# A change to a kernel

A Trainium2 kernel in Tile. Each change is traced through the code before it is run; then its result is given, and at the end why.

## The inputs

From the reference program:

~~~python
D_MODEL = 1024
BATCH = 1
SEQ = 1024
DEPTH = 1
DEC_BATCH = 8
DEC_SEQ = 4
PAST_LEN = 8192
PAGE_SIZE = 128
D_A = D_MODEL
HEAD_A = 64
N_HEADS_A = D_A // HEAD_A
DECAY_LORA = 64
ICLR_LORA = 64
GATE_LORA = 128
RWKV_COLS = 3 * D_A + DECAY_LORA + ICLR_LORA + GATE_LORA
GN_EPS = HEAD_A * 1e-5
D_LRU = D_MODEL
LRU_BLOCKS = 16
LRU_BS = D_LRU // LRU_BLOCKS
CONV_W = 4
LRU_C = 8.0
N_IN = RWKV_COLS + 2 * D_LRU + 2 * D_MODEL
D_FF = ((8 * D_MODEL // 3 + 255) // 256) * 256
ALPHA = (2.0 * DEPTH) ** 0.25
BETA = (8.0 * DEPTH) ** -0.25
LN_EPS = 1e-5
kernel_name = "rwkv7_rglru_gated_hybrid_step"
~~~

The reference program's inputs, by name, type and shape:

~~~text
x_prompt: float32 [1, 1024, 1024]
x_sample: float32 [8, 4, 1024]
state_shift: float32 [1, 8, 1024]
state_wkv: float32 [1, 8, 16, 64, 64]
state_conv: float32 [1, 8, 3, 1024]
state_lru: float32 [1, 8, 1024]
w_in: float32 [1, 1024, 7424]
tmix_mu: float32 [1, 3328]
w0: float32 [1, 1024]
w2_decay: float32 [1, 64, 1024]
a0: float32 [1, 1024]
a2_iclr: float32 [1, 64, 1024]
g2_gate: float32 [1, 128, 1024]
k_k: float32 [1, 1024]
k_a: float32 [1, 1024]
r_k: float32 [1, 16, 64]
lnx_g: float32 [1, 1024]
lnx_b: float32 [1, 1024]
conv_w: float32 [1, 4, 1024]
conv_b: float32 [1, 1024]
lru_wa: float32 [1, 16, 64, 64]
lru_ba: float32 [1, 16, 64]
lru_wi: float32 [1, 16, 64, 64]
lru_bi: float32 [1, 16, 64]
lru_lambda: float32 [1, 1024]
w_o: float32 [1, 1024, 1024]
ln1_g: float32 [1, 1024]
ln1_b: float32 [1, 1024]
w_ffn_gate: float32 [1, 1024, 2816]
w_ffn_up: float32 [1, 1024, 2816]
w_ffn_down: float32 [1, 2816, 1024]
ln2_g: float32 [1, 1024]
ln2_b: float32 [1, 1024]
~~~

## The kernel

This version passes the check below. Parts that the changes do not touch are left out, as marked.

~~~python
import math
from contextlib import ExitStack
import concourse.bass as bass
import concourse.tile as tile
from concourse import mybir
from concourse._compat import with_exitstack
F32 = mybir.dt.float32
F32R = mybir.dt.float32r
I32 = mybir.dt.int32
AF = mybir.ActivationFunctionType
OP = mybir.AluOpType
AX = mybir.AxisListType.X
PSUM = bass.MemoryType.PSUM
DRAM = bass.MemoryType.DRAM
ALPHA = 2.0 ** 0.25
GN_EPS = 64e-5
LN_EPS = 1e-5
DMA_OUT_IN = 7.0
DECAY_SCALE = -0.5 * math.exp(-0.5)
SH, SO, ZO, PO, W = 20, 28, 60, 64, 576
J_R, J_K, J_V, J_LW, J_LG, J_XB, J_GB, J_GA, J_GATEB = 0, 8, 16, 24, 25, 26, 34, 42, 50
(V_W0, V_A0, V_KK, V_KA, V_RK, V_LXG, V_LXB, V_CW0, V_CW1, V_CW2, V_CW3, V_CB, V_BA, V_BI,
 V_LAM, V_L1G, V_L1B) = range(17)
(D_W0H, D_A0H, D_KKH, D_NKK, D_KAH, D_KAQ, D_BAH, D_BIH, D_SP4, D_NSP4) = range(10)
C_ID, C_MP, C_SCAN, C_MS, C_MX, C_MB, C_SEL, C_BONES, C_N = 0, 128, 256, 768, 832, 1344, 1352, 1354, 1482
class Free:
    def __init__(self, tiles):
        self.free = list(tiles)
    def get(self):
        return self.free.pop(0)
    def put(self, *ts):
        self.free.extend(ts)
class Task:
    def __init__(self, gen, prio, ready):
        self.gen, self.prio, self.ready = gen, prio, ready
        self.base = ready
        self.pe = 0.0
class Ticker:
    BACKLOG = 1.0
    def __init__(self):
        self.tasks = []
        self.t = {"PE": 0.0, "ACT": 0.0, "DVE": 0.0}
        self.main = self.cur = Task(None, 0, 0.0)
        self.flags = set()
    def op(self, e, cost):
        c = self.cur
        at = max(self.t[e], c.base, 0.0 if e == "PE" else c.pe)
        if c is self.main and e != "PE":
            at = max(at, self.t["PE"])
        self.t[e] = at + cost
        if e == "PE":
            c.pe = self.t[e] + 0.1
        c.ready = max(c.ready, self.t[e] + 0.08)
    def add(self, gen, prio=1):
        self.tasks.append(Task(gen, prio, self.t["PE"]))
        self.tasks.sort(key=lambda x: x.prio)
    def tick(self):
        ran = False
        prev = self.cur
        for task in list(self.tasks):
            now = self.t["PE"]
            if task.ready > now + 0.1:
                continue
            if task.prio > 0 and max(self.t["ACT"], self.t["DVE"]) > now + self.BACKLOG:
                continue
            self.cur = task
# ... lines 67 to 76 left out
    def idle(self):
        if not self.tick() and self.tasks:
            self.t["PE"] = max(self.t["PE"] + 0.1, min(x.ready for x in self.tasks))
        else:
            self.t["PE"] += 0.05
    def wait(self, *names):
        n = 0
        while not all(x in self.flags for x in names):
            self.idle()
            n += 1
            assert n < 100000, names
    def drain(self):
        n = 0
        while self.tasks:
            self.idle()
            n += 1
            assert n < 100000
@with_exitstack
def tile_hybrid_step(ctx: ExitStack, tc: tile.TileContext, I, O):
    nc = tc.nc
    act, dve, pe, pool, sp = nc.scalar, nc.vector, nc.tensor, nc.gpsimd, nc.sync
    ctx.enter_context(tc.manual_schedule())
    keep = ctx.enter_context(tc.tile_pool(name="keep", bufs=1))
    dram = ctx.enter_context(tc.tile_pool(name="dram", bufs=1, space=DRAM))
    psp = ctx.enter_context(tc.tile_pool(name="psp", bufs=1, space=PSUM))
    banks = [psp.tile([128, 512], F32, name=f"bank{i}") for i in range(8)]
    mgd = dram.tile([8, 128, 1056], F32, name="mgd")
    def size(ap):
        n = 1
        for d in ap.shape[1:]:
            n *= d
        return n
    def A(out, in_, func=AF.Copy, scale=1.0, bias=0.0):
        aps = (not isinstance(scale, float)) + (not isinstance(bias, float))
        tk.op("ACT", 0.093 * (1 + aps) + size(out) / 1200.0)
        return act.activation(out, in_, func, bias=bias, scale=scale)
    def dcost(out, fast=False):
        tk.op("DVE", 0.07 + size(out) / (1920.0 if fast else 960.0))
    def TT(out, a, b, op):
        dcost(out)
        return dve.tensor_tensor(out, a, b, op=op)
    def STT(out, a, s, b, op0, op1):
        dcost(out)
        return dve.scalar_tensor_tensor(out, a, s, b, op0=op0, op1=op1)
    def TS(out, a, s0, s1=None, op0=OP.mult, op1=None):
        dcost(out, True)
        if op1 is None:
            return dve.tensor_scalar(out, a, s0, None, op0=op0)
        return dve.tensor_scalar(out, a, s0, s1, op0=op0, op1=op1)
    def TC(out, a):
        dcost(out)
        return dve.tensor_copy(out, a)
    def RED(out, a):
        dcost(a)
        return dve.tensor_reduce(out, a, op=OP.add, axis=AX)
    def SCAN(out, a, b, init):
        dcost(out)
        return dve.tensor_tensor_scan(out, a, b, init, op0=OP.mult, op1=OP.add)
    def MM(out, lhsT, rhs, start, stop, **kw):
        m, n = lhsT.shape[1], size(rhs)
        tk.op("PE", max(n, 0.8 * m) / 2400.0 if lhsT.dtype == F32R else 4 * max(m, n) / 2400.0)
        return pe.matmul(out, lhsT, rhs, start=start, stop=stop, **kw)
    def TR(out, in_, idn):
        tk.op("PE", 0.107)
        return pe.transpose(out, in_, idn)
    tk = Ticker()
    tick, F = tk.tick, tk.flags
    cst = keep.tile([128, C_N], F32, name="cst")
    sp.dma_start(cst, I["cst"])
    ident = cst[:, C_ID:C_ID + 128]
    class Weights:
        def __init__(self, p, srcs, nraw=2, nsplit=2):
            self.srcs = srcs
            self.raw = [p.tile([128, 8, 128], F32, name=f"wraw{i}") for i in range(nraw)]
            self.h = [p.tile([128, 8, 128], F32R, name=f"wh{i}") for i in range(nsplit)]
            self.l = [p.tile([128, 8, 128], F32R, name=f"wl{i}") for i in range(nsplit)]
            self.nl = 0
            self.parts = 0
            self.fill(0)
        def fill(self, upto):
            while self.nl < len(self.srcs) and self.nl < upto + len(self.raw):
                src, nk = self.srcs[self.nl]
                pool.dma_start(self.raw[self.nl % len(self.raw)][:, :nk], src)
                self.nl += 1
        PARTS = 2
        def split_part(self):
# ... lines 163 to 171 left out
            TT(l, raw, h.bitcast(F32), OP.subtract)
            self.ready = tk.t["DVE"]
            self.parts += 1
            if self.parts % self.PARTS == 0:
                self.fill(self.parts // self.PARTS)
        def get(self, j):
            while self.parts < self.PARTS * (j + 1):
                self.split_part()
            tk.t["PE"] = max(tk.t["PE"], self.ready)
            return self.h[j % len(self.h)], self.l[j % len(self.l)]
        def ahead(self, j, done):
            part = self.parts - self.PARTS * (j + 1)
            if part < self.PARTS and done >= (part + 0.5) / (self.PARTS + 1):
                self.split_part()
    with ExitStack() as zctx:
        zp = zctx.enter_context(tc.tile_pool(name="z", bufs=1))
        def T(name, shape, dt=F32):
            return zp.tile(shape, dt, name=name)
# ... lines 190 to 192 left out
            for pr in range(4):
                for j in (J_R, J_K, J_V, J_XB, J_GB, J_GA, J_GATEB):
                    order += [j + 2 * pr, j + 2 * pr + 1]
        wst = Weights(zp, [(I["win"][j], 8) for j in order])
        mu = T("mu", [128, 26])
        omu = T("omu", [128, 26])
        vec = T("vec", [128, 17, 8])
        dv = T("dv", [128, 10, 8])
        sp.dma_start(mu, I["mu"])
        sp.dma_start(vec, I["vecs"])
        xh = T("xh", [128, 8, 556], F32R)
        xl = T("xl", [128, 8, 556], F32R)
        temps = Free([T(f"t{i}", [128, W]) for i in range(8)])
        def load_x(p):
            src, c0 = (I["xA"], 0) if p == 0 else (I["xB"], 44)
            for k in range(8):
                t = temps.get()
                sp.dma_start(t[:, c0:556], src[:, k])
                A(xh[:, k, c0:556], t[:, c0:556])
                TT(xl[:, k, c0:556], t[:, c0:556], xh[:, k, c0:556].bitcast(F32), OP.subtract)
                temps.put(t)
        load_x(0)
        def derive():
            TS(omu, mu, -1.0, 1.0, op0=OP.mult, op1=OP.add)
            for d, v, s, b in ((D_W0H, V_W0, 0.5, 0.0), (D_A0H, V_A0, 0.5, 0.0), (D_KKH, V_KK, 0.5, 0.0),
# ... lines 218 to 220 left out
            lam = vec[:, V_LAM]
            s0, s1, s2, s3 = [T(f"sm{i}", [128, 8]) for i in range(4)]
            TS(s0, lam, -1.0, None, op0=OP.mult)
            TT(s0, s0, lam, OP.min)
            A(s1, s0, AF.Exp)
            TS(s0, s1, 2.0, None, op0=OP.add)
            dve.reciprocal(s2, s0)
            TT(s0, s1, s2, OP.mult)
            TT(s1, s0, s0, OP.mult)
            TS(s2, s1, 1.0 / 17, 1.0 / 15, op0=OP.mult, op1=OP.add)
            for n in (13, 11, 9, 7, 5, 3, 1):
                TT(s2, s2, s1, OP.mult)
                TS(s2, s2, 1.0 / n, None, op0=OP.add)
            TT(s2, s2, s0, OP.mult)
            TS(s3, lam, -1.0, 0.0, op0=OP.mult, op1=OP.max)
            TS(s2, s2, 2.0, None, op0=OP.mult)
            TT(s2, s2, s3, OP.add)
            TS(dv[:, D_SP4], s2, 4.0, None, op0=OP.mult)
            TS(dv[:, D_NSP4], s2, -4.0, None, op0=OP.mult)
        derive()
        def V(v, q):
            return vec[:, v, q:q + 1]
        def D(d, q):
            return dv[:, d, q:q + 1]
        zrs = Free([T(f"zr{i}", [128, W]) for i in range(2)])
        zlast = T("zlast", [128, 26])
        wa = T("wa", [128, W])
        sgs = [T(f"sg{i}", [128, W]) for i in range(2)]
        rz, kz = T("rz", [128, 2, W]), T("kz", [128, 2, W])
        vzs = [T(f"vz{i}", [128, 2, W]) for i in range(1)]
        rkk = T("rkk", [128, 2, W])
        ge, ta = T("ge", [128, 2, W]), T("ta", [128, 2, W])
        pp = T("pp", [128, 8 * 65 + 40])
        arm = T("arm", [128, 2, 8, 2, 2, 64])
        bk = T("bk", [128, 2, 8, 2, 64])
        rb = T("rb", [128, 2, 8, 64])
        nz = T("nz", [128, 2, 8, 64])
        tdv = T("tdv", [128, 2, 8, 32])
        pc = T("pc", [128, 2, 8])
        pcs = T("pcs", [128, 2, 8])
        bn, bt = T("bn", [128, 32, 32]), T("bt", [128, 32, 32])
        btmp = T("btmp", [128, 256])
        n2 = T("n2", [128, 32])
        sus = [T(f"su{i}", [128, 2, 2, 2, 64]) for i in range(3)]
        xss = [T(f"xs{i}", [128, 2, 64]) for i in range(1)]
        sps = [T(f"sp{i}", [128, 2, 64]) for i in range(1)]
        bkh = [T(f"bkh{i}", [128, 2, 2, 64]) for i in range(2)]
        bkt = [T(f"bkt{i}", [128, 2, 128]) for i in range(2)]
        ybs = Free([T(f"yb{i}", [128, 8, 64]) for i in range(2)])
        y1s = Free([T(f"y1_{i}", [128, 2, 256]) for i in range(2)])
        gss = Free([T(f"gs{i}", [128, 3, 8]) for i in range(4)])
        sst = T("sst", [128, 8, 64])
        xcar, hcar = T("xcar", [128, 8, 3]), T("hcar", [128, 8])
        las = [T(f"la{i}", [128, 2, 2, 128]) for i in range(2)]
        lws = [T(f"lw{i}", [128, 2, 2, 128]) for i in range(2)]
        ars, bks = T("ars", [128, 2, 2, 32]), T("bks", [128, 2, 2, 32])
        scs = T("scs", [128, 2, 64])
        zs = T("zs", [128, 2, 32])
        s0t = T("s0t", [128, 2, 8, 64])
        arx = T("arx", [128, 8, 64])
        v4 = T("v4", [128, 4, 32])
        bks2 = T("bks2", [128, 2, 64])
        bkts = T("bkts", [128, 64])
        uvs = T("uvs", [128, 64])
        xsm = T("xsm", [128, 64])
        ysm = T("ysm", [128, 2, 64])
        h0s = T("h0s", [128, 8, 8])
        scrN = dram.tile([68, 1024], F32, name="scrN")
        scrZ = dram.tile([68, 1024], F32, name="scrZ")
        scrT = dram.tile([64, 1024], F32, name="scrT")
        ssd = dram.tile([2, 2, 2, 8, 32], F32, name="ssd")
        sss = dram.tile([2, 2, 32], F32, name="sss")
        maskP = cst[:, C_MP:C_MP + 128]
        scanm = cst[:, C_SCAN:C_SCAN + 512]
        maskS = cst[:, C_MS:C_MS + 64]
        maskX = cst[:, C_MX:C_MX + 512].rearrange("p (b t) -> p b t", b=8)
        maskB = cst[:, C_MB:C_MB + 8]
        sel = cst[:, C_SEL:C_SEL + 2]
        bones = cst[:, C_BONES:C_BONES + 128]
        dve.memset(pp, 1.0)
        for v in vzs:
            dve.memset(v[:, :, 0:SO], 0.0)
        for s in range(2):
            pool.memset(rkk[:, s], 0.0)
        sp.dma_start(h0s, I["h0"])
        G = Free([banks[0], banks[1]])
        Bk = Free([banks[2], banks[3], banks[4]])
        bank_m, bank_c, bank_y = banks[5], banks[6], banks[7]
        units = [(p, pr) for p in range(2) for pr in range(4)]
        SLOT = 4
        def gemm_tile(idx, p, j, consume):
            wh, wl = wst.get(idx)
            rw = j < 26
            pieces = ((0 if rw else 8, 300), (300, 556)) if p == 0 else ((44, 556),)
            slot = SLOT if p == 0 else 3
            for pi, (c0, c1) in enumerate(pieces):
                ps = G.get()
                n = 0
                for k in range(8):
                    for a, b in ((wh, xh), (wh, xl), (wl, xh)):
                        MM(ps[:, :c1 - c0], a[:, k], b[:, k, c0:c1], start=n == 0, stop=n == 23)
                        n += 1
                        if n % slot == 0:
                            wst.ahead(idx, (24 * pi + n) / (24 * len(pieces)))
                            tick()
                consume(c0 + SH, c1 + SH, ps, pi == len(pieces) - 1)
                G.put(ps)
        def rwkv_consume(p, j, dst, done=None):
            state = {}
            def f(t0, t1, ps, last):
                if not state:
                    state["zr"] = zrs.get()
                zr = state["zr"]
                n = t1 - t0
                A(zr[:, t0:t1], ps[:, :n])
                d0 = max(t0, SO)
                A(dst[:, d0:t1], ps[:, d0 - t0:n], AF.Copy, scale=omu[:, j:j + 1])
                if last:
                    if p == 1:
                        A(zr[:, PO - 1:PO], zlast[:, j:j + 1])
                    STT(dst[:, PO:W], zr[:, PO - 1:W - 1], mu[:, j:j + 1], dst[:, PO:W], OP.mult, OP.add)
                    if p == 0:
                        STT(dst[:, SO:ZO], zr[:, SO - 8:ZO - 8], mu[:, j:j + 1], dst[:, SO:ZO], OP.mult, OP.add)
                        A(zlast[:, j:j + 1], zr[:, W - 1:W])
                    zrs.put(zr)
                    if done:
                        done()
            return f
        def evac(dst, func=AF.Copy, scale=1.0, done=None):
            def f(t0, t1, ps, last):
                A(dst[:, t0:t1], ps[:, :t1 - t0], func, scale=scale)
                if last and done:
                    done()
            return f
        def span(p):
            return slice(SO if p == 0 else PO, W)
        def pieces(p):
            return ((SO, 320), (320, W)) if p == 0 else ((PO, W),)
        def bg_mm(p, lhsT, rhs, use):
            for t0, t1 in pieces(p):
                while not Bk.free:
                    yield
                ps = Bk.get()
                MM(ps[:lhsT.shape[1], :t1 - t0], lhsT, rhs[:, t0:t1], start=True, stop=True)
                yield
                use(t0, t1, ps)
                Bk.put(ps)
            yield
        def get_temp():
            while not temps.free:
                yield
            return temps.get()
        def wkv(u):
            p, pr = units[u]
            sl = span(p)
            la, vz = las[u % 2], vzs[0]
            for i in range(2):
                while (u, "rk", i) not in F:
                    yield
                q = 2 * pr + i
                r, k = rz[:, i], kz[:, i]
                t1 = yield from get_temp()
                yield from bg_mm(p, la[0:64, i, 0], wa[0:64],
                                 lambda a, b, ps: A(t1[:, a:b], ps[:, :b - a], AF.Tanh, 0.5, D(D_W0H, q)))
                A(t1[:, sl], t1[:, sl], AF.Copy, DECAY_SCALE, DECAY_SCALE)
                SCAN(t1[:, PO:W], scanm, t1[:, PO:W], 0.0)
                if p == 0:
                    for t in range(1, 4):
                        c = SO + 8 * t
                        TT(t1[:, c:c + 8], t1[:, c:c + 8], t1[:, c - 8:c], OP.add)
                yield
                t4 = yield from get_temp()
                yield from bg_mm(p, la[64:128, i, 0], wa[64:128],
                                 lambda a, b, ps: A(t4[:, a:b], ps[:, :b - a], AF.Tanh, 0.5, D(D_A0H, q)))
                ppp = pp[:, 0:520].rearrange("p (c t) -> p c t", t=65)
# ... lines 396 to 400 left out
                yield
                t5 = yield from get_temp()
                A(t5[:, sl], t4[:, sl], AF.Identity, D(D_KAH, q), D(D_KAQ, q))
                t6 = yield from get_temp()
                A(t6[:, sl], k[:, sl], AF.Square, V(V_KK, q))
                TT(t5[:, sl], t5[:, sl], k[:, sl], OP.mult)
                yield
                if i == 0:
                    while u > 0 and not ((u - 1, "chain") in F and (u - 1, "samp") in F and (u - 1, "fin") in F):
                        yield
                A(pc[:, i], ppp[:, :, 64])
# ... lines 412 to 419 left out
                if p == 0:
                    TT(bks[:, i, 1], t5[:, SO:ZO], t1[:, SO:ZO], OP.mult)
                yield
                yield from bg_mm(p, sel, t6, lambda a, b, ps: A(t5[0:2, a:b], ps[0:2, :b - a]))
                for f in range(2):
                    sp.dma_start(ssd[:, f, i], t5[0:2, PO:W].rearrange("h (c f t) -> h f c t", f=2, t=32)[:, f])
# ... lines 426 to 490 left out
            def part(g):
                f = g % 2
                return nz[32 * g:32 * g + 32, :, :, 32 * f:32 * f + 32].rearrange("p i c t -> p (i c) t")
# ... lines 494 to 567 left out
            def ahead(c):
                if c >= 0:
                    for i in range(2):
                        TS(bkh[c % 2][:, i], bk[:, i, c], pc[:, i, c:c + 1], None, op0=OP.mult)
                m = 128 if c < 7 else 64
                for i in range(2):
                    TR(mv[0:m, i], vz[:, i, PO + 64 * c:PO + 64 * c + m], ident)
                if c >= 0:
                    for i in range(2):
                        TR(mv[:, 2 + i], bkh[c % 2][:, i].rearrange("p a t -> p (a t)"), ident)
            def ahead_evac(c):
                if c >= 0:
                    A(sus[c % 3][0:64, :, :, 1, :],
                      mv[0:64, 0:2, None, 64:128].to_broadcast([64, 2, 2, 64]))
                if c < 7:
                    A(sus[(c + 1) % 3][64:128, :, :, 0, :],
                      mv[64:128, 0:2, None, 0:64].to_broadcast([64, 2, 2, 64]))
                if c >= 0:
                    A(bkt[c % 2], mv[:, 2:4])
# ... lines 587 to 603 left out
            def rbu(c, h):
                hb = slice(64 * h, 64 * h + 64)
                par = slice(64 * (c % 2), 64 * (c % 2) + 64)
                for i in range(2):
                    MM(yv[par, (c // 2) % 2, i, h], rb[hb, i, c], sus[c % 3][hb, i, 1, h],
                              start=False, stop=True, skip_group_check=True)
            def y_done(c):
                rbu(c, 1)
                if c % 4 == 3:
                    while not ybs.free:
                        yield
                    yb = ybs.get()
                    A(yb, bank_y.rearrange("p (g v) -> p g v", v=64))
                    tk.add(finish(u, c // 4, yb), 2)
            for c in range(8):
# ... lines 619 to 626 left out
                if c:
                    yield from y_done(c - 1)
                for i in range(2):
                    for h in range(2):
                        MM(yv[par, slot, i, h], arm[:, i, c, h, 1], su[:, i, 0, h],
                                  start=c % 4 < 2 and i == 0 and h == 0, stop=False, skip_group_check=True)
                for h in range(2):
                    hb = slice(64 * h, 64 * h + 64)
                    TT(spt[hb], su[hb, :, 0, h], pc[hb, :, c:c + 1].to_broadcast([64, 2, 64]), OP.mult)
                yield
                for h in range(2):
# ... lines 638 to 640 left out
                A(su[0:64, :, 1, 0], cu[0:64])
                TC(su[64:128, :, 1, 1], cu[64:128])
                yield
                rbu(c, 0)
# ... lines 645 to 656 left out
                yield
            TR(bank_c[0:64, 0:128], sst[:, 2 * pr], ident)
            yield from y_done(7)
            if p == 1:
                for i in range(2):
                    pool.dma_start(O["wkv_p"][2 * pr + i], sst[:, 2 * pr + i])
            F.add((u, "chain"))
        def group_norm(y, ng):
            g3 = gss.get()
            s, v, t = [g3[:, x, 0:ng] for x in range(3)]
            bc = [128, ng, 64]
            RED(s, y)
            TS(s, s, 1.0 / 64, None, op0=OP.mult)
            TT(y, y, s.rearrange("p (g o) -> p g o", o=1).to_broadcast(bc), OP.subtract)
            sq = yield from get_temp()
            sqv = sq[:, 0:64 * ng].rearrange("p (g v) -> p g v", v=64)
            A(sqv, y, AF.Square)
            yield
            RED(v, sqv)
            temps.put(sq)
            TS(v, v, 1.0 / 64, GN_EPS, op0=OP.mult, op1=OP.add)
            TS(s.bitcast(I32), v.bitcast(I32), 1, None, op0=OP.logical_shift_right)
            TS(s.bitcast(I32), s.bitcast(I32), -1.0, float(0x5F3759DF), op0=OP.mult, op1=OP.add)
            for _ in range(3):
                TT(t, s, s, OP.mult)
                TT(t, t, v, OP.mult)
                TS(t, t, -0.5, 1.5, op0=OP.mult, op1=OP.add)
                TT(s, s, t, OP.mult)
            TT(y, y, s.rearrange("p (g o) -> p g o", o=1).to_broadcast(bc), OP.mult)
            gss.put(g3)
            yield
        def gate_out(u, y1, c0, n):
            p, pr = units[u]
            la, vz, sg = las[u % 2], vzs[0], sgs[p]
            cs = slice(c0, c0 + n)
            while not Bk.free:
                yield
            pbo = Bk.get()
            bo = pbo[:, 0:2 * n].rearrange("p (i t) -> p i t", i=2)
            for i in range(2):
                MM(bo[:, i], bones, rkk[:, i, cs], start=True, stop=True)
            yield
            tb = yield from get_temp()
            bv = tb[:, 0:2 * n].rearrange("p (i t) -> p i t", i=2)
            TT(bv, bo, vz[:, :, cs], OP.mult)
            TT(y1, y1, bv, OP.add)
            temps.put(tb)
            for i in range(2):
                MM(bo[:, i], la[:, i, 1], sg[:, cs], start=True, stop=True)
            yield
            TT(y1, y1, bo, OP.mult)
            Bk.put(pbo)
            while (u, "p2") not in F:
                yield
            STT(y1, ta[:, :, cs], 1.0, y1, OP.add, OP.mult)
            TT(y1, y1, ge[:, :, cs], OP.add)
            o = 1024 if c0 == SO else 512 * p + c0 - PO
            for i in range(2):
                pool.dma_start(mgd[2 * pr + i, :, o:o + n], y1[:, i])
            yield
        def finish(u, cg, yb):
            p, pr = units[u]
            yield from group_norm(yb, 8)
            while not (Bk.free and y1s.free):
                yield
            ps, y1 = Bk.get(), y1s.get()
            yv = yb.rearrange("p (s i h) v -> p s i (h v)", s=2, i=2)
            pv = ps.rearrange("p (i s t) -> p i s t", i=2, s=2)
            for i in range(2):
                for s in range(2):
                    TR(pv[:, i, s], yv[:, s, i], ident)
            yield
            for i in range(2):
                q = 2 * pr + i
                A(y1[:, i], ps[:, 256 * i:256 * i + 256], AF.Identity, V(V_LXG, q), V(V_LXB, q))
            Bk.put(ps)
            ybs.put(yb)
            yield from gate_out(u, y1, PO + 256 * cg, 256)
            y1s.put(y1)
            if cg == 1:
                while p == 0 and (u, "samp") not in F:
                    yield
                F.add((u, "fin"))
        def sample(u):
            p, pr = units[u]
            vz = vzs[0]
            while (u, "v") not in F:
                yield
            while not Bk.free:
                yield
            ps = Bk.get()
            ps2 = None
            for i in range(2):
                TC(v4, vz[:, i, None, SO:ZO].to_broadcast([128, 4, 32]))
                TC(bks2, bks[:, i].rearrange("p a t -> p (a t)")[:, None, :].to_broadcast([128, 2, 64]))
                TT(arx, ars[:, i].rearrange("p a t -> p (a t)")[:, None, :].to_broadcast([128, 8, 64]), maskX, OP.mult)
                TR(ps[:, 0:128], v4.rearrange("p a t -> p (a t)"), ident)
                TR(ps[:, 128:256], bks2.rearrange("p a t -> p (a t)"), ident)
                yield
                for h in range(2):
                    b = slice(64 * h + 32, 64 * h + 64)
                    A(uvs[b], ps[b, 64 * h:64 * h + 64])
                    hb = slice(64 * h, 64 * h + 64)
                    A(bkts[hb], ps[hb, 128 + 64 * h:192 + 64 * h])
                yield
                xy = ps[:, 256:320]
                for h in range(2):
                    hb = slice(64 * h, 64 * h + 64)
                    kb = slice(64 * h + 32, 64 * h + 64)
                    for b in range(8):
                        MM(xy[hb], arx[hb, b], s0t[hb, i, b], start=b == 0, stop=False,
                                  skip_group_check=True)
                    MM(xy[hb], scs[kb, i], uvs[kb], start=False, stop=False, skip_group_check=True)
# ... lines 770 to 780 left out
                for h in range(2):
                    a, b = slice(64 * h, 64 * h + 32), slice(64 * h + 32, 64 * h + 64)
                    MM(xy[b], scs[a, i, 32:64], uvs[a], start=False, stop=True, skip_group_check=True)
                TT(arx, uvs[:, None, :].to_broadcast([128, 8, 64]),
                   maskB.rearrange("p (b o) -> p b o", o=1).to_broadcast([128, 8, 64]), OP.mult)
                A(ysm[:, i], xy)
                yield
                while not Bk.free:
                    yield
                ps2 = Bk.get()
                for h in range(2):
                    hb = slice(64 * h, 64 * h + 64)
                    MM(ps2[hb], bkts[hb], arx[hb].rearrange("p b v -> p (b v)"), start=True, stop=True)
                yield
                TT(s0t[:, i], s0t[:, i], ps2.rearrange("p (b v) -> p b v", b=8), OP.add)
                TT(s0t[:, i], s0t[:, i], pcs[:, i].rearrange("p (b o) -> p b o", o=1).to_broadcast([128, 8, 64]), OP.mult)
                Bk.put(ps2)
                pool.dma_start(O["wkv_s"][2 * pr + i], s0t[:, i].rearrange("p b v -> p (b v)"))
                yield
            yield from group_norm(ysm, 2)
            while not y1s.free:
                yield
            y1 = y1s.get()
            for i in range(2):
                for h in range(2):
                    b = slice(64 * h + 32, 64 * h + 64)
                    MM(ps[64 * h:64 * h + 64, 32 * i:32 * i + 32], ysm[b, i], ident[b, b],
                              start=True, stop=True)
            yield
            yt = y1[:, :, 0:32]
            for i in range(2):
                q = 2 * pr + i
                A(yt[:, i], ps[:, 32 * i:32 * i + 32], AF.Identity, V(V_LXG, q), V(V_LXB, q))
            Bk.put(ps)
            yield from gate_out(u, yt, SO, 32)
            y1s.put(y1)
            F.add((u, "samp"))
        def lru(u, xps):
            p, pr = units[u]
            sl = span(p)
            lw = lws[u % 2]
            av, mv, iv = [], [], []
            for i in range(2):
                q = 2 * pr + i
                xp = xps[i]
                ut = yield from get_temp()
                A(ut[:, sl], xp[:, sl], AF.Identity, V(V_CW3, q), V(V_CB, q))
                for j in range(3):
                    STT(ut[:, PO:W], xp[:, PO - 3 + j:W - 3 + j], V(V_CW0 + j, q), ut[:, PO:W], OP.mult, OP.add)
                    if p == 0:
                        o = SO - 24 + 8 * j
                        STT(ut[:, SO:ZO], xp[:, o:o + 32], V(V_CW0 + j, q), ut[:, SO:ZO], OP.mult, OP.add)
                if p == 0:
                    A(xcar[:, q], xp[:, W - 3:W])
                    pool.dma_start(O["conv_s"][:, q], xp[:, SO + 8:ZO])
                else:
                    pool.dma_start(O["conv_p"][:, q], xp[:, W - 3:W])
                temps.put(xp)
                yield
                t1 = yield from get_temp()
                yield from bg_mm(p, lw[:, i, 0], ut,
                                 lambda a, b, ps: A(t1[:, a:b], ps[:, :b - a], AF.Tanh, 0.5, D(D_BAH, q)))
                t5 = yield from get_temp()
                yield from bg_mm(p, lw[:, i, 1], ut,
                                 lambda a, b, ps: A(t5[:, a:b], ps[:, :b - a], AF.Tanh, 0.5, D(D_BIH, q)))
                t2 = yield from get_temp()
                A(t2[:, sl], t1[:, sl], AF.Exp, D(D_NSP4, q), D(D_NSP4, q))
                STT(t5[:, sl], t5[:, sl], 1.0, ut[:, sl], OP.add, OP.mult)
# ... lines 849 to 851 left out
                STT(t1[:, sl], ut[:, sl], 1.0, t1[:, sl], OP.add, OP.mult)
                temps.put(ut)
                av.append(t2), mv.append(t1), iv.append(t5)
                yield
            while (u, "gb") not in F:
                yield
            for i in range(2):
# ... lines 859 to 861 left out
            for i in range(2):
# ... lines 863 to 878 left out
                TT(ge[:, i, sl], ge[:, i, sl], m[:, sl], OP.mult)
                temps.put(a, m, b)
                yield
            F.add((u, "lru"))
        def gate_b(u, i, tb):
            p, pr = units[u]
            sl = span(p)
            while (u, "lru") not in F:
                yield
            STT(ge[:, i, sl], tb[:, sl], 1.0, ge[:, i, sl], OP.add, OP.mult)
            temps.put(tb)
            if i == 1:
                F.add((u, "p2"))
        def temp_wait():
            while not temps.free:
                tick()
            return temps.get()
        idx = 0
        for u, (p, pr) in enumerate(units):
            la, lw = las[u % 2], lws[u % 2]
            sp.dma_start(la, I["lora"][pr])
            sp.dma_start(lw, I["lruw"][pr])
            if pr == 0:
                sg = sgs[p]
                if p == 1:
                    tk.wait((u - 1, "ew"))
                    load_x(1)
                def lw_done():
                    A(wa[0:64, span(p)], wa[0:64, span(p)], AF.Tanh)
                def lg_done():
                    A(sg[:, span(p)], sg[:, span(p)], AF.Tanh, 0.5)
                    TS(sg[:, span(p)], sg[:, span(p)], 0.5, 0.5, op0=OP.mult, op1=OP.add)
                gemm_tile(idx, p, J_LW, rwkv_consume(p, J_LW, wa, lw_done))
                gemm_tile(idx + 1, p, J_LG, rwkv_consume(p, J_LG, sg, lg_done))
                idx += 2
            if u:
                tk.wait((u - 1, "ew"))
            for j, dst in ((J_R, rz), (J_K, kz)):
                for i in range(2):
                    f = (lambda i=i: F.add((u, "rk", i))) if j == J_K else None
                    gemm_tile(idx, p, j + 2 * pr + i, rwkv_consume(p, j + 2 * pr + i, dst[:, i], f))
                    idx += 1
                    if j == J_K and i == 0:
                        tk.add(wkv(u), 0)
            if u:
                tk.wait((u - 1, "fin"))
            if p == 0:
                sp.dma_start(s0t, I["s0"][pr])
            vz = vzs[0]
            for i in range(2):
                f = (lambda: F.add((u, "v"))) if i == 1 else None
                gemm_tile(idx, p, J_V + 2 * pr + i, rwkv_consume(p, J_V + 2 * pr + i, vz[:, i], f))
                idx += 1
            xps = []
            for i in range(2):
                q = 2 * pr + i
                xp = temp_wait()
                if p == 0:
                    sp.dma_start(xp[:, SO - 24:SO], I["convb"][:, q])
                else:
                    A(xp[:, PO - 3:PO], xcar[:, q])
                gemm_tile(idx, p, J_XB + q, evac(xp))
                idx += 1
                xps.append(xp)
            tk.add(lru(u, xps), 3)
            for i in range(2):
                f = (lambda: F.add((u, "gb"))) if i == 1 else None
                gemm_tile(idx, p, J_GB + 2 * pr + i, evac(ge[:, i], done=f))
                idx += 1
            for i in range(2):
                gemm_tile(idx, p, J_GA + 2 * pr + i, evac(ta[:, i], AF.Tanh, 0.5))
                idx += 1
            for i in range(2):
                tb = temp_wait()
                gemm_tile(idx, p, J_GATEB + 2 * pr + i, evac(tb, AF.Tanh, 0.5,
                                                            lambda i=i, tb=tb: tk.add(gate_b(u, i, tb), 2)))
                idx += 1
        tk.drain()
        sp.dma_start(O["lru_p"], hcar)
    G = Free([banks[0], banks[1], banks[2]])
    TP = [banks[3], banks[4], banks[5], banks[6]]
    PIECES = ((0, 384), (384, 768), (768, 1056))
    with ExitStack() as fctx:
        fp = fctx.enter_context(tc.tile_pool(name="f", bufs=1))
        hh = fp.tile([128, 8, 1056], F32R, name="hh")
        hl = fp.tile([128, 8, 1056], F32R, name="hl")
        acc = fp.tile([128, 8, 1056], F32, name="acc")
        l1 = fp.tile([128, 2, 8], F32, name="l1")
        lng = fp.tile([128, 2, 1024], F32, name="lng")
        st = [fp.tile([128, 2, 6], F32, name=f"st{i}") for i in range(2)]
        ag = [fp.tile([128, 4], F32, name=f"ag{i}") for i in range(2)]
# ... lines 970 to 973 left out
        def gemm_pieces(wh, wl, mh, ml, nk, pieces, consume, ahead=None):
            for x, pi in enumerate(pieces):
# ... lines 976 to 986 left out
                consume(pi, c0, c1, ps)
                G.put(ps)
        def blocks(pi):
            c0, c1 = PIECES[pi]
            return [(b, min(b + 128, c1)) for b in range(c0, c1, 128)]
        nstat = [0]
        def stats(pa, pb, m):
            n = nstat[0] % 2
            nstat[0] += 1
            for x, ps in enumerate((pa, pb)):
                dve.bn_stats(st[n][0:m, x], ps[0:m])
            a = ag[n]
            dve.bn_aggr(a[0:m, 0:2], st[n][0:m])
            TS(a[0:m, 2:3], a[0:m, 1:2], LN_EPS, None, op0=OP.add)
            A(a[0:m, 2:3], a[0:m, 2:3], AF.Sqrt)
            dve.reciprocal(a[0:m, 3:4], a[0:m, 2:3])
            return a
        with ExitStack() as octx:
            op_ = octx.enter_context(tc.tile_pool(name="o", bufs=1))
            woh = op_.tile([128, 8, 8, 128], F32R, name="woh")
            wol = op_.tile([128, 8, 8, 128], F32R, name="wol")
            wraw = [op_.tile([128, 8, 128], F32, name=f"woraw{i}") for i in range(2)]
# ... lines 1009 to 1013 left out
            xts = [op_.tile([128, 384], F32, name=f"xt{i}") for i in range(2)]
            yns = [op_.tile([128, 1024], F32, name=f"yn{i}") for i in range(2)]
# ... lines 1016 to 1054 left out
                    def cons(pi, c0, c1, ps, j=j):
                        xt = xts[j % 2]
                        sp.dma_start(xt[:, 0:c1 - c0], I["xT"][j, :, c0:c1])
                        STT(acc[:, j, c0:c1], xt[:, 0:c1 - c0], ALPHA, ps[:, :c1 - c0], OP.mult, OP.add)
# ... lines 1059 to 1061 left out
        with ExitStack() as hctx:
            hp = hctx.enter_context(tc.tile_pool(name="hid", bufs=1))
            SPL = (6, 6, 5, 5)
# ... lines 1065 to 1075 left out
            uh = hp.tile([128, 6, 1056], F32R, name="uh")
            ul = hp.tile([128, 6, 1056], F32R, name="ul")
            sg2 = hp.tile([128, 1056], F32, name="sg2")
            hts = [hp.tile([128, 384], F32, name=f"ht{i}") for i in range(2)]
            outs = [hp.tile([128, 1024], F32, name=f"out{i}") for i in range(2)]
            idx = 0
            def ln2(pi):
                for n, (b0, b1) in enumerate(blocks(pi)):
                    m = b1 - b0
                    pa, pb = TP[2 * (n % 2)], TP[2 * (n % 2) + 1]
                    for k in range(8):
                        TR((pa, pb)[k // 4][0:m, 128 * (k % 4):128 * (k % 4) + 128],
                                     acc[:, k, b0:b1], ident)
                    yield
                    a = stats(pa, pb, m)
# ... lines 1091 to 1098 left out
            for s, n in enumerate(SPL):
                for t in range(n):
                    def c_gate(pi, c0, c1, ps):
                        A(sg2[:, c0:c1], ps[:, :c1 - c0], AF.Silu)
                    def c_up(pi, c0, c1, ps, t=t):
                        ht = hts[pi % 2][:, 0:c1 - c0]
                        TT(ht, sg2[:, c0:c1], ps[:, :c1 - c0], OP.mult)
                        A(uh[:, t, c0:c1], ht)
                        TT(ul[:, t, c0:c1], ht, uh[:, t, c0:c1].bitcast(F32), OP.subtract)
# ... lines 1108 to 1112 left out
                for pis in (((0,), (1,), (2,)) if last else ((0, 1, 2),)):
                    for j in range(8):
                        def c_down(pi, c0, c1, ps, j=j):
                            TT(acc[:, j, c0:c1], acc[:, j, c0:c1], ps[:, :c1 - c0], OP.add)
# ... lines 1117 to 1119 left out
                    if last:
                        tk.add(ln2(pis[0]))
            tk.drain()
    sp.dma_start(O["shift"][0:1], I["xtok"][1023:1024])
    sp.dma_start(O["shift"][1:9], I["xtok"][1048:1056])
def _consts():
    import numpy as np
    c = np.zeros((128, C_N), np.float32)
    p = np.arange(128)
    c[:, C_ID:C_ID + 128] = np.eye(128)
    t = np.arange(64)
    s = (p % 64)[:, None]
    c[:, C_MP:C_MP + 64] = s < t
    c[:, C_MP + 64:C_MP + 128] = s <= t
    c[:, C_SCAN:C_SCAN + 512] = (np.arange(512) % 64) != 0
    t = np.arange(32)
    s = (p % 32)[:, None]
    same = (s % 8) == (t % 8)
    c[:, C_MS:C_MS + 32] = same & (s < t)
    c[:, C_MS + 32:C_MS + 64] = same & (s <= t)
    c[:, C_MX:C_MX + 512] = (np.arange(8)[:, None] == (np.arange(64) % 8)).reshape(1, 512)
    c[:, C_MB:C_MB + 8] = (p % 8)[:, None] == np.arange(8)
    c[:, C_SEL:C_SEL + 2] = (p // 64)[:, None] == np.arange(2)
    c[:, C_BONES:C_BONES + 128] = (p // 64)[:, None] == (p // 64)
    return c
def _layout(inputs):
    import numpy as np
    x = {k: np.asarray(v) for k, v in inputs.items()}
    f = np.ascontiguousarray
    g = lambda n: x[n][0]
    d = {}
    xp = x["x_prompt"][0]
    xs = x["x_sample"].transpose(1, 0, 2).reshape(32, 1024)
    z4 = np.zeros((4, 1024), np.float32)
    ch = lambda a: f(a.T.reshape(8, 128, -1).transpose(1, 0, 2))
    d["xA"] = ch(np.concatenate([g("state_shift"), xs, z4, xp[:512]]))
    d["xB"] = ch(xp[512:])
    d["xtok"] = f(np.concatenate([xp, xs]))
    d["xT"] = f(d["xtok"].T.reshape(8, 128, 1056))
    cols = lambda w: f(w.reshape(-1, 128, w.shape[1] // 128, 128).transpose(2, 1, 0, 3))
    d["win"] = cols(g("w_in"))
    d["wo"] = cols(g("w_o"))
    d["wgu"] = f(np.stack([cols(g("w_ffn_gate")), cols(g("w_ffn_up"))], 1))
    d["wdn"] = cols(g("w_ffn_down"))
    d["mu"] = f(g("tmix_mu").reshape(26, 128).T)
    v = [g("w0"), g("a0"), g("k_k"), g("k_a"), g("r_k").reshape(-1), g("lnx_g"), g("lnx_b"),
         *g("conv_w"), g("conv_b"), g("lru_ba").reshape(-1), g("lru_bi").reshape(-1), g("lru_lambda"),
         g("ln1_g"), g("ln1_b")]
    d["vecs"] = f(np.stack(v).reshape(17, 8, 128).transpose(2, 0, 1))
    la = np.stack([np.concatenate([g("w2_decay"), g("a2_iclr")]), g("g2_gate")])
    d["lora"] = f(la.reshape(2, 128, 4, 2, 128).transpose(2, 1, 3, 0, 4))
    lw = np.zeros((4, 128, 2, 2, 128), np.float32)
    for n, nm in enumerate(("lru_wa", "lru_wi")):
        w = g(nm).reshape(4, 2, 2, 64, 64)
        for h in range(2):
            s = slice(64 * h, 64 * h + 64)
            lw[:, s, :, n, s] = w[:, :, h].transpose(0, 2, 1, 3)
    d["lruw"] = lw
    s0 = g("state_wkv").reshape(8, 4, 2, 2, 64, 64)
    d["s0"] = f(s0.transpose(1, 3, 5, 2, 0, 4).reshape(4, 128, 2, 8, 64))
    d["convb"] = f(g("state_conv").transpose(2, 1, 0).reshape(8, 128, 24).transpose(1, 0, 2))
    d["h0"] = f(g("state_lru").T.reshape(8, 128, 8).transpose(1, 0, 2))
    d["ln2_g"], d["ln2_b"] = f(g("ln2_g")), f(g("ln2_b"))
    d["cst"] = _consts()
    return d
_OUTS = {"y": (1056, 1024), "shift": (9, 1024), "wkv_p": (8, 128, 64), "conv_p": (128, 8, 3), "lru_p": (128, 8),
         "wkv_s": (8, 128, 512), "conv_s": (128, 8, 24), "lru_s": (128, 8, 8)}
def _results(r):
    import numpy as np
    y = r["y"]
    yp = y[:1024].reshape(1, 1024, 1024)
    ys = y[1024:].reshape(4, 8, 1024).transpose(1, 0, 2)
    wp = r["wkv_p"].reshape(16, 64, 64).transpose(0, 2, 1)[None, None]
    ws = r["wkv_s"].reshape(16, 64, 8, 64).transpose(2, 0, 3, 1)[None]
    cp = r["conv_p"].transpose(2, 1, 0).reshape(1, 1, 3, 1024)
    cs = r["conv_s"].reshape(128, 8, 3, 8).transpose(3, 2, 1, 0).reshape(1, 8, 3, 1024)
    lp = r["lru_p"].T.reshape(1, 1, 1024)
    ls = r["lru_s"].transpose(2, 1, 0).reshape(1, 8, 1024)
    out = (yp, ys, r["shift"][0:1][None], wp, cp, lp, r["shift"][1:9][None], ws, cs, ls)
    return tuple(np.ascontiguousarray(o) for o in out)
def kernel(**inputs):
    import concourse.bacc as bacc
    from concourse.bass_utils import run_bass_kernel_spmd
    nc = bacc.Bacc("TRN2", target_bir_lowering=False, num_devices=1)
    arrays, I, O = {}, {}, {}
    for name, a in _layout(inputs).items():
        arrays[f"in_{name}"] = a
        I[name] = nc.dram_tensor(f"in_{name}", a.shape, mybir.dt.from_np(a.dtype), kind="ExternalInput").ap()
    for name, shape in _OUTS.items():
        O[name] = nc.dram_tensor(f"out_{name}", shape, F32, kind="ExternalOutput").ap()
# ... lines 1210 to 1214 left out
~~~

## The check

Each version is built for the chip and then run in the instruction-level simulator with its race detector on. The run must end, and the outputs must be finite and agree with the reference within bounds. A version can fail by a data race, a semaphore race, a deadlock, NaN or inf, wrong values, a read of memory that it has not written, or a refusal by the build. The simulator fills memory that was never written with NaN and refuses most reads of bytes that still belong to an earlier tile. Tile gives a tile its slot at its first write; tiles of one tag take their slots in the order in which the code first writes them, while other ready work may be reordered; a deadlock over slots is found when the kernel is built.

## Change 1, to the kernel above

~~~diff
--- before.py
+++ after.py
@@ -22,7 +22,7 @@
 (V_W0, V_A0, V_KK, V_KA, V_RK, V_LXG, V_LXB, V_CW0, V_CW1, V_CW2, V_CW3, V_CB, V_BA, V_BI,
  V_LAM, V_L1G, V_L1B) = range(17)
 (D_W0H, D_A0H, D_KKH, D_NKK, D_KAH, D_KAQ, D_BAH, D_BIH, D_SP4, D_NSP4) = range(10)
-C_ID, C_MP, C_SCAN, C_MS, C_MX, C_MB, C_SEL, C_BONES, C_N = 0, 128, 256, 768, 832, 1344, 1352, 1354, 1482
+C_ID, C_MP, C_SCAN, C_MS, C_MX, C_MB, C_SEL, C_BONES, C_N = 0, 128, 256, 768, 832, 896, 904, 906, 1034
 class Free:
     def __init__(self, tiles):
         self.free = list(tiles)
@@ -202,7 +202,7 @@
         sp.dma_start(vec, I["vecs"])
         xh = T("xh", [128, 8, 556], F32R)
         xl = T("xl", [128, 8, 556], F32R)
-        temps = Free([T(f"t{i}", [128, W]) for i in range(8)])
+        temps = Free([T(f"t{i}", [128, W]) for i in range(9)])
         def load_x(p):
             src, c0 = (I["xA"], 0) if p == 0 else (I["xB"], 44)
             for k in range(8):
@@ -247,7 +247,7 @@
         wa = T("wa", [128, W])
         sgs = [T(f"sg{i}", [128, W]) for i in range(2)]
         rz, kz = T("rz", [128, 2, W]), T("kz", [128, 2, W])
-        vzs = [T(f"vz{i}", [128, 2, W]) for i in range(1)]
+        vzs = [T(f"vz{i}", [128, 2, W]) for i in range(2)]
         rkk = T("rkk", [128, 2, W])
         ge, ta = T("ge", [128, 2, W]), T("ta", [128, 2, W])
         pp = T("pp", [128, 8 * 65 + 40])
@@ -272,14 +272,12 @@
         sst = T("sst", [128, 8, 64])
         xcar, hcar = T("xcar", [128, 8, 3]), T("hcar", [128, 8])
         las = [T(f"la{i}", [128, 2, 2, 128]) for i in range(2)]
-        lws = [T(f"lw{i}", [128, 2, 2, 128]) for i in range(2)]
+        lw = T("lw", [128, 2, 2, 128])
         ars, bks = T("ars", [128, 2, 2, 32]), T("bks", [128, 2, 2, 32])
         scs = T("scs", [128, 2, 64])
         zs = T("zs", [128, 2, 32])
         s0t = T("s0t", [128, 2, 8, 64])
-        arx = T("arx", [128, 8, 64])
         v4 = T("v4", [128, 4, 32])
-        bks2 = T("bks2", [128, 2, 64])
         bkts = T("bkts", [128, 64])
         uvs = T("uvs", [128, 64])
         xsm = T("xsm", [128, 64])
@@ -293,7 +291,7 @@
         maskP = cst[:, C_MP:C_MP + 128]
         scanm = cst[:, C_SCAN:C_SCAN + 512]
         maskS = cst[:, C_MS:C_MS + 64]
-        maskX = cst[:, C_MX:C_MX + 512].rearrange("p (b t) -> p b t", b=8)
+        maskX = cst[:, C_MX:C_MX + 64].rearrange("p (b o t) -> p b o t", b=8, o=1)
         maskB = cst[:, C_MB:C_MB + 8]
         sel = cst[:, C_SEL:C_SEL + 2]
         bones = cst[:, C_BONES:C_BONES + 128]
@@ -373,7 +371,9 @@
         def wkv(u):
             p, pr = units[u]
             sl = span(p)
-            la, vz = las[u % 2], vzs[0]
+            la, vz = las[u % 2], vzs[u % 2]
+            while u > 0 and (u - 1, "p2") not in F:
+                yield
             for i in range(2):
                 while (u, "rk", i) not in F:
                     yield
@@ -687,7 +687,7 @@
             yield
         def gate_out(u, y1, c0, n):
             p, pr = units[u]
-            la, vz, sg = las[u % 2], vzs[0], sgs[p]
+            la, vz, sg = las[u % 2], vzs[u % 2], sgs[p]
             cs = slice(c0, c0 + n)
             while not Bk.free:
                 yield
@@ -739,19 +739,23 @@
                 F.add((u, "fin"))
         def sample(u):
             p, pr = units[u]
-            vz = vzs[0]
+            vz = vzs[u % 2]
             while (u, "v") not in F:
                 yield
             while not Bk.free:
                 yield
             ps = Bk.get()
-            ps2 = None
+            ax = yield from get_temp()
+            arx = ax[:, 0:512].rearrange("p (b t) -> p b t", b=8)
             for i in range(2):
                 TC(v4, vz[:, i, None, SO:ZO].to_broadcast([128, 4, 32]))
-                TC(bks2, bks[:, i].rearrange("p a t -> p (a t)")[:, None, :].to_broadcast([128, 2, 64]))
-                TT(arx, ars[:, i].rearrange("p a t -> p (a t)")[:, None, :].to_broadcast([128, 8, 64]), maskX, OP.mult)
+                TT(arx.rearrange("p b (s t) -> p b s t", t=8),
+                   ars[:, i].rearrange("p a (s t) -> p (a s) t", t=8)[:, None].to_broadcast([128, 8, 8, 8]),
+                   maskX.to_broadcast([128, 8, 8, 8]), OP.mult)
                 TR(ps[:, 0:128], v4.rearrange("p a t -> p (a t)"), ident)
-                TR(ps[:, 128:256], bks2.rearrange("p a t -> p (a t)"), ident)
+                TC(v4.rearrange("p (c a) t -> p c (a t)", c=2),
+                   bks[:, i].rearrange("p a t -> p (a t)")[:, None, :].to_broadcast([128, 2, 64]))
+                TR(ps[:, 128:256], v4.rearrange("p a t -> p (a t)"), ident)
                 yield
                 for h in range(2):
                     b = slice(64 * h + 32, 64 * h + 64)
@@ -797,6 +801,7 @@
                 Bk.put(ps2)
                 pool.dma_start(O["wkv_s"][2 * pr + i], s0t[:, i].rearrange("p b v -> p (b v)"))
                 yield
+            temps.put(ax)
             yield from group_norm(ysm, 2)
             while not y1s.free:
                 yield
@@ -818,7 +823,8 @@
         def lru(u, xps):
             p, pr = units[u]
             sl = span(p)
-            lw = lws[u % 2]
+            while (u, "ew") not in F:
+                yield
             av, mv, iv = [], [], []
             for i in range(2):
                 q = 2 * pr + i
@@ -895,9 +901,7 @@
             return temps.get()
         idx = 0
         for u, (p, pr) in enumerate(units):
-            la, lw = las[u % 2], lws[u % 2]
-            sp.dma_start(la, I["lora"][pr])
-            sp.dma_start(lw, I["lruw"][pr])
+            sp.dma_start(las[u % 2], I["lora"][pr])
             if pr == 0:
                 sg = sgs[p]
                 if p == 1:
@@ -920,15 +924,14 @@
                     idx += 1
                     if j == J_K and i == 0:
                         tk.add(wkv(u), 0)
-            if u:
-                tk.wait((u - 1, "fin"))
-            if p == 0:
-                sp.dma_start(s0t, I["s0"][pr])
-            vz = vzs[0]
+            vz = vzs[u % 2]
             for i in range(2):
                 f = (lambda: F.add((u, "v"))) if i == 1 else None
                 gemm_tile(idx, p, J_V + 2 * pr + i, rwkv_consume(p, J_V + 2 * pr + i, vz[:, i], f))
                 idx += 1
+            if u:
+                tk.wait((u - 1, "p2"))
+            sp.dma_start(lw, I["lruw"][pr])
             xps = []
             for i in range(2):
                 q = 2 * pr + i
@@ -941,6 +944,10 @@
                 idx += 1
                 xps.append(xp)
             tk.add(lru(u, xps), 3)
+            if u:
+                tk.wait((u - 1, "fin"))
+            if p == 0:
+                sp.dma_start(s0t, I["s0"][pr])
             for i in range(2):
                 f = (lambda: F.add((u, "gb"))) if i == 1 else None
                 gemm_tile(idx, p, J_GB + 2 * pr + i, evac(ge[:, i], done=f))
@@ -1137,7 +1144,7 @@
     same = (s % 8) == (t % 8)
     c[:, C_MS:C_MS + 32] = same & (s < t)
     c[:, C_MS + 32:C_MS + 64] = same & (s <= t)
-    c[:, C_MX:C_MX + 512] = (np.arange(8)[:, None] == (np.arange(64) % 8)).reshape(1, 512)
+    c[:, C_MX:C_MX + 64] = np.eye(8).reshape(1, 64)
     c[:, C_MB:C_MB + 8] = (p % 8)[:, None] == np.arange(8)
     c[:, C_SEL:C_SEL + 2] = (p // 64)[:, None] == np.arange(2)
     c[:, C_BONES:C_BONES + 128] = (p // 64)[:, None] == (p // 64)
~~~

### Trace

1. The diff in order, without judgement.
 - Constants: `C_MB, C_SEL, C_BONES, C_N` become 896, 904, 906, 1034; `cst` shrinks.
 - `temps` goes from 8 to 9, `vzs` from 1 to 2. `lws` (2 tiles) becomes one `lw`. `arx` and `bks2` are removed.
 - `maskX` becomes `[128,8,1,8]`; `_consts` writes `np.eye(8)`.
 - `wkv` uses `vzs[u % 2]` and first waits for `(u-1,"p2")`; `gate_out` and `sample` use `vzs[u % 2]`.
 - `sample` borrows a temp `ax` for `arx`, and `v4` serves both transposes.
 - `lru` waits for `(u,"ew")`.
 - Main: `lw` is loaded after `(u-1,"p2")`; the `fin` wait and the `s0t` load move behind `tk.add(lru…)`.

2. Mask. The old table held 1 where `t % 8 == b`, t in 0..63. The new one is eye(8) repeated over s, with t = 8s + t'. For b=3, t=11: s=1, t'=3, eye[3,3]=1; old 11%8=3. Equal. Columns: 832+64=896, 896+8=904, 904+2=906, 906+128=1034. No overlap.

3. Is the new multiply legal? Output, `ars` view and mask are each `[128,8,8,8]`: three free dimensions beyond the partition. The Trainium skill lists tensor_tensor as three 3-D patterns, with partitions counted separately. `ars[:, i]` has a-stride 32 = 4·8, so `(a s)` merges with step 8. The mask steps are 8, 0, 1. All in SBUF, all starting at partition 0. Legal.

4. SBUF space. Change: +4608 (vz) +2304 (temp) −2048 (lw) −2048 (arx) −512 (bks2) −1792 (cst) = +512 bytes. The total, padded to 32 bytes:
 - cst 4160; weight tiles 24576; mu, omu, vec, dv 1120; xh and xl 35584: 65440.
 - temps 20736, sm 128, zr 4608, zlast 128, wa 2304, sg 4608: 97952.
 - rz/kz 9216, vz 9216, rkk 4608, ge/ta 9216, pp 2240: 132448.
 - arm 16384, bk 8192, rb 4096, nz 4096, tdv 2048, pc/pcs 128: 167392.
 - bn/bt 8192, btmp 1024, n2 128, su 6144, xs and sp 1024, bkh 2048, bkt 2048, yb 4096, y1 4096, gs 384, sst 2048, xcar/hcar 128: 198752.
 - las 4096, lw 2048, ars/bks/scs/zs 1792, s0t 4096, v4 512, bkts/uvs/xsm 768, ysm 512, h0s 256: 212832.
 The skill's SBUF page gives about 208 KiB usable, 212992 bytes. It fits with 160 bytes over, as far as printed tiles go.

5. `v4` used twice. `TC(v4, vz…)`, `TR(ps[:, 0:128], v4…)`, then `TC` of bks into the same bytes. The second copy must follow the PE read; the tile dependency on `v4` gives that wait. Flat layout: `(c a) t -> c (a t)` gives [2,64], the old `bks2`. The second TR writes columns 128:256, no accumulation being open there. Closed.

6. `vzs[u % 2]`. Are columns 0..63 written in both slots? The memset loop covers 0:28 of each. Units 0 and 1 are p=0, writing 28..576 through pieces starting at t0=20 with `d0=max(20,28)`. Units 4 to 7 rewrite only 64..576 and leave finite old columns. Overwrite: unit u's V gemm reuses unit u−2's slot, and main waited for `(u-2,"fin")` in iteration u−1; for p=0 that includes `samp`. Closed.

7. `lw`. Load for u follows `tk.wait((u - 1, "p2"))`. p2 is added by `gate_b` after `(u-1,"lru")`, set at the end of lru(u−1), past all its `lw` matmuls. lru(u) is added after the load. At u=0 no earlier reader exists. The order holds.

8. `s0t`. Could sample(u) read it before its load is issued? "v" is now set before the load, so that flag no longer protects it. At u=0, main emits V (2 tiles) and XB (2 tiles) first. Per tile about 24·(0.125+0.107)=5.6 us, so the load comes about 22 us of ticker time after `("rk",1)`. The adding of `sample` is in left-out lines. What is printed: wkv must do i=1's elementwise work after rk 1, then send `ssd` to DRAM, a round trip being set at `DMA_OUT_IN = 7.0`, and sample consumes `scs`. The `[68,1024]` scratch tiles suggest its 4 small blocks go through a second DRAM trip with the solve. That estimate puts the first `s0t[hb, i, b]` read beyond 30 us. A margin, not a flag; it remains a residual risk.
 For later p=0 units, wkv(u) waits for `fin` of u−1 before writing `pc`, so its remaining work plus those trips again comes after main's load. The load after `fin(u-1)` does not overwrite data sample(u−1) still needs.

9. `ge`, `ta`. Main writes them in GB and GA, after the moved `fin` wait. gate_out(u−1) has read both by then. `s0t` and `ge` stay behind that wait; only V and XB moved ahead, V having its own slot.

10. Flag cycles. p2(u−1) needs lru(u−1), which needs ew(u−1) and gb(u−1), neither depending on unit u. wkv(u) waits for p2(u−1); lru(u) for ew(u), set by wkv(u), which needs rk(u) and the flags of u−1. fin(u−1) needs p2(u−1). No loop.

11. Temps. lru: i=0 peaks at xp1+ut+t1+t5+t2=5; i=1 at 7, then 6 kept. With two `tb`, 9: exactly the pool, where 8 was short. sample's `ax` makes 10. Can it lock? sample holding `ax` asks only for a PSUM bank, then releases. gate_out can hold a bank while seeking a temp, but a starved second `finish` stops earlier, in `group_norm`, without a bank. Both in gate_out at once with sample in its loop is a narrow case. wkv(u+1) takes none until p2(u), so lru(u) does not compete with it.
 `load_x(1)` calls `temps.get()` without a wait. With lru(3) mid-way, the 7-temp state has no printed yield before `temps.put(ut)`, though lines between are left out. Tick's inner lines are left out.

12. Weighing. No certain fault emerged. The riskiest new access is sample's read of `s0t`, whose load now follows "v"; what closes it is the round trips through the scratch tiles in `wkv` with `DMA_OUT_IN`, by timing. Next come the temp count and the 160-byte margin. The forecast is a pass, with those three as the ways it could fail.

Verdict before the run: it passes the check (chance of passing: 73 in 100).

### Result

The version passed the check.

## Why change 1 passed

A near version was refused by the build:

~~~text
ValueError: Not enough space for pool "z" with 204.28125 kb per partition, max_allocated=0 in MemoryType.SB. There was 203.78125 kb per partition left
  Pool allocated at kernel.py:187
  line 1218, in kernel: tile_hybrid_step(tc, I, O)
~~~

From that version to this one:

~~~diff
--- before.py
+++ after.py
@@ -279,5 +279,4 @@
         s0t = T("s0t", [128, 2, 8, 64])
         v4 = T("v4", [128, 4, 32])
-        bks2 = T("bks2", [128, 2, 64])
         bkts = T("bkts", [128, 64])
         uvs = T("uvs", [128, 64])
@@ -751,10 +750,11 @@
             for i in range(2):
                 TC(v4, vz[:, i, None, SO:ZO].to_broadcast([128, 4, 32]))
-                TC(bks2, bks[:, i].rearrange("p a t -> p (a t)")[:, None, :].to_broadcast([128, 2, 64]))
                 TT(arx.rearrange("p b (s t) -> p b s t", t=8),
                    ars[:, i].rearrange("p a (s t) -> p (a s) t", t=8)[:, None].to_broadcast([128, 8, 8, 8]),
                    maskX.to_broadcast([128, 8, 8, 8]), OP.mult)
                 TR(ps[:, 0:128], v4.rearrange("p a t -> p (a t)"), ident)
-                TR(ps[:, 128:256], bks2.rearrange("p a t -> p (a t)"), ident)
+                TC(v4.rearrange("p (c a) t -> p c (a t)", c=2),
+                   bks[:, i].rearrange("p a t -> p (a t)")[:, None, :].to_broadcast([128, 2, 64]))
+                TR(ps[:, 128:256], v4.rearrange("p a t -> p (a t)"), ident)
                 yield
                 for h in range(2):
~~~

The tightest place is SBUF space in pool "z". The near version asked for 204.28125 kb per partition with 203.78125 kb left: 209184 against 208672 bytes, 512 too many. That is one `bks2 = T("bks2", [128, 2, 64])`, 2·64·4 = 512 bytes. Dropping it gives 208672 bytes, exactly what was left, so nothing is spare. The rule comes from the message: a pool must fit in what the earlier pools leave.

The lines that keep it right are `TC(v4.rearrange("p (c a) t -> p c (a t)", c=2), ...)` and the second `TR(ps[:, 128:256], v4...)`. `v4` is `[128, 4, 32]`, 128 columns like `bks2`, so the copy fits. It must follow the first `TR(ps[:, 0:128], v4...)`, which reads the old contents. The code issues them in that order, and Tile's tracking of write after read supplies the wait between the engines. The two transposes write separate columns of `ps`.

The other shrinkages, the 64-column `maskX`, the borrowed `ax` and the single `lw`, serve the same budget. The pass settles neither the chip nor other schedules (not run).

The trace in hindsight. The forecast was right; step 4 decided the space question and step 5 the reuse of `v4`. Step 4's total is exact: 212832 − 4160 for `cst` = 208672 bytes for "z". False in step 4: "It fits with 160 bytes over". The message left 208672 bytes, so 0 were spare; the allocator's total was 212832, against the approximate 208 KiB of the skill page. Step 12 repeats it as "the 160-byte margin".

Step 8 rested on left-out lines and a timing estimate; the pass settles for this build that `s0t` was loaded before its reads. Step 11 leaned on left-out parts of `lru`, `sample` and `tick`; the pass settles that temps did not lock here.

To carry over. When a change trades buffers in a nearly full SBUF pool, add every tile in bytes, treat the page's approximate 208 KiB as no exact limit, and check that a reused tile's second write follows its first read.
